# A change to a kernel

A Trainium2 kernel in raw Bass. Each change is traced through the code before it is run; then its result is given, and at the end why.

## The inputs

From the reference program:

~~~python
D_MODEL = 1024
BATCH = 1
SEQ = 1024
DEPTH = 1
N_META = 16
EPS = 1e-6
MLA_HEADS = 8
MLA_NOPE = 64
MLA_ROPE = 32
MLA_V = 64
Q_LORA = 384
KV_LORA = 256
ROPE_BASE = 10000.0
Q_BLOCK = 128
MLA_WIDTH = MLA_HEADS * MLA_V
HG_HEADS = 4
HG_DK = 128
HG_DV = 128
HG_CHUNK = 64
HG_FWIDTH = HG_HEADS * HG_DK
HG_WIDTH = HG_HEADS * HG_DV
N_GROUPS = 8
EXPERTS_PER_GROUP = 8
N_EXPERTS = N_GROUPS * EXPERTS_PER_GROUP
TOP_K = 2
D_EXPERT = 256
MOE_BLOCK = 128
IN_SIZES = (Q_LORA, KV_LORA, MLA_ROPE, HG_FWIDTH, HG_FWIDTH, HG_WIDTH, HG_WIDTH, D_MODEL, D_MODEL)
D_IN = sum(IN_SIZES)
kernel_name = 'hybrid_mla_hgrn2_hiermoe_block'
_drawn_inputs = setup_inputs
def setup_inputs(seed: int = 0) -> dict:
    key = jax.random.key(seed)
    ks = jax.random.split(key, 24)
    f32 = jnp.float32
    def nrm(k, shape, scale):
        return jax.random.normal(k, shape, f32) * scale
    def gain(k, shape):
        return 1.0 + 0.02 * jax.random.normal(k, shape, f32)
    return {
        'x': nrm(ks[0], (BATCH, SEQ, D_MODEL), 1.0),
        'meta_tokens': nrm(ks[1], (N_META, D_MODEL), 1.0),
        'attn_norm': gain(ks[2], (DEPTH, D_MODEL)),
        'w_in': nrm(ks[3], (DEPTH, D_MODEL, D_IN), D_MODEL ** -0.5),
        'q_norm': gain(ks[4], (DEPTH, Q_LORA)),
        'w_uq': nrm(ks[5], (DEPTH, Q_LORA, MLA_HEADS * (MLA_NOPE + MLA_ROPE)), Q_LORA ** -0.5),
        'kv_norm': gain(ks[6], (DEPTH, KV_LORA)),
        'w_ukv': nrm(ks[7], (DEPTH, KV_LORA, MLA_HEADS * (MLA_NOPE + MLA_V)), KV_LORA ** -0.5),
        'lb_table': nrm(ks[8], (DEPTH + 1, HG_FWIDTH), 0.5),
        'hg_norm': gain(ks[9], (DEPTH, HG_WIDTH)),
        'w_br_mla': nrm(ks[10], (DEPTH, MLA_WIDTH, D_MODEL), MLA_WIDTH ** -0.5),
        'w_br_hgrn': nrm(ks[11], (DEPTH, HG_WIDTH, D_MODEL), HG_WIDTH ** -0.5),
        'b_gate': nrm(ks[12], (DEPTH, 2, D_MODEL), 0.02),
        'w_out': nrm(ks[13], (DEPTH, D_MODEL, D_MODEL), D_MODEL ** -0.5),
        'ffn_norm': gain(ks[14], (DEPTH, D_MODEL)),
        'w_group': nrm(ks[15], (DEPTH, D_MODEL, N_GROUPS), D_MODEL ** -0.5),
        'b_group': nrm(ks[16], (DEPTH, N_GROUPS), 0.01),
        'w_route': nrm(ks[17], (DEPTH, D_MODEL, N_EXPERTS), D_MODEL ** -0.5),
        'b_route': nrm(ks[18], (DEPTH, N_EXPERTS), 0.01),
        'w1': nrm(ks[19], (DEPTH, N_EXPERTS, D_MODEL, D_EXPERT), D_MODEL ** -0.5),
        'w3': nrm(ks[20], (DEPTH, N_EXPERTS, D_MODEL, D_EXPERT), D_MODEL ** -0.5),
        'w2': nrm(ks[21], (DEPTH, N_EXPERTS, D_EXPERT, D_MODEL), D_EXPERT ** -0.5),
        'final_norm': gain(ks[22], (D_MODEL,)),
    }
def setup_inputs(seed=0):
    import zlib
    import numpy as np
    out = dict(_drawn_inputs(seed))
    spreads = {}
    factors = {'attn_norm': 3.287,
     'q_norm': 8.0,
     'kv_norm': 8.0,
     'hg_norm': 15.547,
     'b_gate': 6.649,
     'b_group': 36.88,
     'b_route': 39.944,
     'final_norm': 7.975,
     'ffn_norm': 8.0,
     'w_group': 2.729,
     'w_route': 2.915,
     'w1': 2.715}
    for name, (base, spread) in spreads.items():
        noise = np.random.default_rng([zlib.crc32(name.encode()), seed]).standard_normal(out[name].shape)
        drawn = base * np.exp(spread * noise) if base else spread * noise
        out[name] = __import__('jax').numpy.asarray(drawn.astype(out[name].dtype))
    for name, factor in factors.items():
        out[name] = (out[name] * factor).astype(out[name].dtype)
    return out
~~~

## The kernel

This version passes the check below. Parts that the changes do not touch are left out, as marked.

~~~python
from contextlib import ExitStack
import numpy as np
import concourse.bass as bass
from concourse import mybir
F32 = mybir.dt.float32
F32R = mybir.dt.float32r
I32 = mybir.dt.int32
U32 = mybir.dt.uint32
ACT = mybir.ActivationFunctionType
ALU = mybir.AluOpType
AX = mybir.AxisListType
P = 128
D = 1024
DK = D // P
SEQ = 1024
TT = SEQ // P
META = 16
NT = SEQ + META
EPS = 1e-6
QL, KVL, ROPE = 384, 256, 32
NOPE, VD, HEADS = 64, 64, 8
QH = NOPE + ROPE
HG = 4
# ... lines 24 to 31 left out
C_GM = C_HG + 512
# ... lines 33 to 46 left out
        self.eng, self.sem, self.base, self.k = eng, sem, 0, 0
# ... lines 48 to 50 left out
    def link(self, ins):
        self.mark(ins)
        self.eng.wait_ge(self.sem, self.base + self.k)
# ... lines 54 to 70 left out
        self.rope_cos, self.rope_sin = a["rope_cos"], a["rope_sin"]
# ... lines 72 to 78 left out
    def sem(name):
        made.append(nc.alloc_semaphore(name=name))
        return made[-1]
# ... lines 82 to 87 left out
def mm3(pe, out, lh, ll, rh, rl, start, stop):
    pe.matmul(out, lh, rh, start=start, stop=False)
    pe.matmul(out, lh, rl, start=False, stop=False)
    return pe.matmul(out, ll, rh, start=False, stop=stop)
def project_part(nc, g, sem):
    NCH = SEQ // CH
    NB = 2 * DK
# ... lines 95 to 105 stand in the diff
            kd, vt, ot, v = sx("h_kd", [P, NT]), sx("h_vt", [P, NT]), sx("h_ot", [P, TT, P]), sx("h_v", [P, TT + 1, P])
        ckh, ckl = sb("h_ckh", [P, 2, NT], F32R), sb("h_ckl", [P, 2, NT], F32R)
        sb("h_rest", [P, 96])
        w = [sb(f"h_w{b}", [P, DK, P]) for b in range(2)]
        wh = [sb(f"h_wh{b}", [P, DK, P], F32R) for b in range(2)]
        wl = [sb(f"h_wl{b}", [P, DK, P], F32R) for b in range(2)]
        lb_raw, lb, oml, hgain = sb("h_lb_raw", [P, 2, HG]), sb("h_lb", [P, HG]), sb("h_oml", [P, HG]), sb("h_hgain", [P, HG])
        lbd, lgain = sb("h_lbd", [P, HG]), sb("h_lgain", [P, 5])
        bias = sb("h_bias", [P, NB])
        dec = sb("h_dec", [P, NCH])
        ss, st = sb("h_ss", [P, TT]), sb("h_st", [P, 2, TT + 1])
        with ExitStack() as early:
            sx = lambda n, s: early.enter_context(nc.sbuf_tensor(n, s, F32))
            reset, sg = sx("h_reset", [P, NT]), [sx(f"h_sg{b}", [P, SEQ]) for b in range(2)]
# ... lines 120 to 122 left out
        right = lambda n, sh: g.qkv.enter_context(nc.sbuf_tensor(n, sh, F32, side="right"))
        g.QT, g.KT = right("QT", [QH, HEADS, SEQ]), right("KT", [QH, HEADS, NT])
        g.V = right("V", [P, HEADS, TT + 1, VD])
# ... lines 126 to 132 left out
        cos, sin, turned_q, kpe = f, k, lf, q
# ... lines 134 to 141 left out
        wh_ok, wl_ok, mm = sem("h_wh_ok"), sem("h_wl_ok"), sem("h_mm")
# ... lines 143 to 151 left out
        otr, on_ok, hi_ok, lo_ok, sg_ok = sem("h_otr"), sem("h_on_ok"), sem("h_hi_ok"), sem("h_lo_ok"), sem("h_sg_ok")
        sg_out = [sem(f"h_sg_out{b}") for b in range(2)]
        pp_ok = sem("h_pp_ok")
# ... lines 155 to 160 stand in the diff
        w_src = g.w_in[0].rearrange("(p j) n -> p j n", j=DK)
        q_src = g.w_uq[0].rearrange("(j p) (h c) -> p j h c", p=P, h=HEADS)
        kv_src = g.w_ukv[0].rearrange("(j p) (h c) -> p j h c", p=P, h=HEADS)
        NORM_TILES, NORM_SIZE, NORM_COLS = (range(0, 3), range(3, 5)), (QL, KVL), ([(0, 512), (512, 512)], THIRDS)
        NORM_HI, NORM_LO = (cqh, ckh), (cql, ckl)
        bank = lambda i, a=0, n=512, rows=P: g.ps[0:rows, i * 512 + a:i * 512 + a + n]
        chunked = lambda t, c=META: t[:, c:c + SEQ].rearrange("p (c t) -> p c t", t=CH)
        REAL, FULL = [(0, 512), (512, 512)], THIRDS
        turned_u = lambda n, rows: g.ps[:, (4 + 2 * (n % 2)) * 512:(6 + 2 * (n % 2)) * 512].rearrange(
# ... lines 170 to 180 stand in the diff
        at_piece = [sum(len(cols_of(m)) for m in range(J)) for J in range(len(JOBS) + 1)]
        PIECES = [(J, n) for n in range(3) for J in range(2)] + [(J, n) for J in range(2, len(JOBS)) for n in range(len(cols_of(J)))]
        spot = {piece: p for p, piece in enumerate(PIECES)}
        ended = lambda J: spot[J, len(cols_of(J)) - 1] + 1
        PER_BLOCK, LAST_BLOCK = 20, 30
        ORDER = [0, TT, 1, 2, 3, 4, 5, 6, 7]
# ... lines 187 to 190 left out
        def used(t, J):
            kind = JOBS[J][0]
            if kind == "p":
                return t[J % 2][:, :, 0:ROPE]
# ... lines 195 to 197 left out
        def piece_at(B, p):
            return PIECES[at_piece[4 * B] + p]
# ... lines 200 to 207 stand in the diff
            def load_x(n):
                rows, col = place(ORDER[n])
                if rows == META:
                    sp.dma_start(x[n][0:META, :], g.meta_tokens).then_inc(x_in[n], 16)
                else:
                    sp.dma_start(x[n], g.x[0, col - META:col - META + P, :]).then_inc(x_in[n], 16)
            def load_w(J):
                kind, r = JOBS[J]
                flat = w[J % 2][:, :, :].rearrange("p j n -> p (j n)")
# ... lines 217 to 222 stand in the diff
                    for j in range(2):
                        sp.dma_start(flat[:, j * 512:(j + 1) * 512].rearrange("p (h c) -> p h c", h=HEADS),
                                     part[:, j, :, :]).then_inc(w_in[J % 2], 16)
                else:
                    part = q_src[:, :, :, NOPE:QH] if kind == "R" else q_src[:, :, 4 * r:4 * r + 4, 0:NOPE]
                    size = HEADS * ROPE
                    for j in range(3):
                        sp.dma_start(flat[:, j * size:(j + 1) * size].rearrange("p (h c) -> p h c", h=part.shape[2]),
                                     part[:, j, :, :]).then_inc(w_in[J % 2], 16)
# ... lines 232 to 238 left out
            load_w(1)
# ... lines 240 to 243 left out
                sp.dma_start(hgain[:, :], g.hg_norm[0].rearrange("(h p) -> p h", p=P)).then_inc(cst_in, 16)
            with nc.allow_non_contiguous_dma(reason="a small bias turned once"):
# ... lines 246 to 259 stand in the diff
            for r in range(2):
                sp.wait_ge(rq_ok, r + 1)
                for c in range(4):
                    sp.dma_start(g.QT[NOPE:QH, 4 * r + c, :], rope_q[r][c * ROPE:(c + 1) * ROPE, 0:SEQ]).then_inc(rope_out, 16)
            sp.wait_ge(rope_out, 32 * HEADS)
        def gpsimd(pool):
# ... lines 266 to 277 left out
            pool.memset(reset[:, 0:1], 0.0).then_inc(cst, 1)
# ... lines 279 to 285 left out
            pool.wait_ge(g.masks, 2)
            pool.affine_select(out=g.mask[:, :], in_=g.mask[:, :], compare_op=ALU.is_ge, fill=-1e30, base=0,
# ... lines 288 to 296 stand in the diff
            def sums(n):
                rows, _ = place(ORDER[n])
# ... lines 299 to 302 left out
                act.activation(st[0:rows, 1, n:n + 1], st[0:rows, 0, n:n + 1], ACT.Sqrt, scale=1.0 / D,
                               bias=g.eps[0:rows, :]).then_inc(root_ok, 1)
            def high_u(n):
                rows, col = place(ORDER[n])
                act.wait_ge(u_tr, n + 1)
                act.activation(g.uTh[:, :, col:col + rows], turned_u(n, rows), ACT.Copy).then_inc(uh_ok, 1)
# ... lines 309 to 314 stand in the diff
                kind, r = JOBS[J]
                c, m = cols_of(J)[n]
                p = spot[J, n]
                src = bank(p % 3, 0, m)
                act.wait_ge(mm, p + 1)
                if kind == "f":
                    if r:
                        act.wait_ge(b_ok, 3 * r)
                    act.activation(f[:, c:c + m], src, ACT.Sigmoid).then_inc(sig_f, 1)
# ... lines 324 to 329 left out
                elif kind == "g":
                    act.activation(gt[r % 2][:, c:c + m], src, ACT.Sigmoid).then_inc(sig_g, 1)
                elif kind in "ck":
                    j = r if kind == "c" else 3 + r
                    if j == 1:
                        act.wait_ge(m_ok, 4 * (HG - 1) + 2)
                    act.activation(raw[j][:, c:c + m], src, ACT.Copy).then_inc(raw_ok, 1)
                elif kind == "p":
                    if n == 0:
                        act.wait_ge(m_ok, 4 * HG)
                    act.activation(kpe[0:ROPE, c:c + m], bank(p % 3, 0, m, ROPE), ACT.Copy).then_inc(pp_ok, 1)
# ... lines 341 to 347 stand in the diff
                        act.wait_ge(sg_out[0], 16 * (NB // 2))
                        act.wait_ge(sg_out[1], 16 * (NB // 2))
                    act.activation(g.V[0:rows, :, n, :], bank(p % 3, 0, 512, rows).rearrange("p (h c) -> p h c", h=HEADS),
                                   ACT.Copy).then_inc(hv_ok, 1)
                elif kind in "KN":
                    head = 2 * (n // 3) if kind == "K" else 4 * r + 2 * (n // 2)
                    for b in range(2):
                        src = g.ps[NOPE * b:NOPE * (b + 1), (p % 3) * 512:(p % 3) * 512 + m]
# ... lines 356 to 359 left out
            def root(z):
                for n, (c, m) in enumerate(NORM_COLS[z]):
                    act.wait_ge(ms_mm, 2 * z + n + 1)
                    act.activation(rt[:, c:c + m], bank(3 + n, 0, m), ACT.Sqrt, scale=1.0 / NORM_SIZE[z],
                                   bias=g.eps[:, :]).then_inc(nr_ok, 1)
            def high_n(z):
                for j in NORM_TILES[z]:
                    act.wait_ge(n_ok, j + 1)
                    act.activation(NORM_HI[z][:, j - NORM_TILES[z][0], :], raw[j][:, 0:NORM_HI[z].shape[2]],
                                   ACT.Copy).then_inc(nh_ok, 1)
# ... lines 370 to 406 left out
            for B in range(HG + 1):
                r = B - 1
                splits = first_half(B)
                for s in range(PER_BLOCK if B < HG else LAST_BLOCK):
# ... lines 411 to 431 left out
                    if s == 16:
                        if r >= 0:
                            act.wait_ge(sq_ok, TT * r + TT)
                            act.activation(ss[:, :], ss[:, :], ACT.Sqrt, scale=1.0 / P, bias=g.eps[:, :]).then_inc(rt_ok, 1)
                        if B < HG:
                            split(4 * B + 4)
                            decays(B)
                            values(B)
# ... lines 440 to 453 stand in the diff
                if JOBS[J][0] != "R":
                    for n in range(len(cols_of(J))):
# ... lines 456 to 460 left out
        def vector(dve):
            c = Steps(dve, dv)
            def scaled(n):
                rows, _ = place(ORDER[n])
# ... lines 465 to 476 left out
            def low(J):
                dve.wait_ge(wh_ok, J + 1)
                low_part = wh[J % 2][:, :, ROPE:2 * ROPE] if JOBS[J][0] == "p" else used(wl, J)
                dve.tensor_tensor(low_part, used(w, J), used(wh, J).bitcast(F32), ALU.subtract).then_inc(wl_ok, 1)
# ... lines 481 to 548 left out
            def squares_n(z):
                width = NORM_HI[z].shape[2]
                if z:
                    dve.wait_ge(ms_mm, 2)
                for j in NORM_TILES[z]:
                    dve.wait_ge(raw_ok, sum(len(cols_of(LAT + m)) for m in range(j + 1)))
                    one = raw[j][:, 0:width]
                    if j == NORM_TILES[z][0]:
                        c.link(dve.tensor_tensor(sq[:, 0:width], one, one, ALU.mult))
                    else:
                        c.link(dve.tensor_tensor(sq_part[:, 0:width], one, one, ALU.mult))
                        ins = dve.tensor_tensor(sq[:, 0:width], sq[:, 0:width], sq_part[:, 0:width], ALU.add)
                        if j == NORM_TILES[z][-1]:
                            ins.then_inc(ns_ok, 1)
                        else:
                            c.link(ins)
            def normed_n(z):
                width = NORM_HI[z].shape[2]
                dve.wait_ge(nr_ok, (2, 5)[z])
                c.link(dve.reciprocal(rt[:, 0:width], rt[:, 0:width]))
                for j in NORM_TILES[z]:
                    one = raw[j][:, 0:width]
                    ins = dve.scalar_tensor_tensor(out=one, in0=one, scalar=lgain[:, j:j + 1], in1=rt[:, 0:width],
                                                   op0=ALU.mult, op1=ALU.mult)
                    ins.then_inc(n_ok, 1)
                dve.wait_ge(n_ok, NORM_TILES[z][-1] + 1)
            def low_n(z):
                width = NORM_HI[z].shape[2]
                dve.wait_ge(ns_ok, 2)
                for j in NORM_TILES[z]:
                    dve.wait_ge(nh_ok, j + 1)
                    hi, lo = (t[z][:, j - NORM_TILES[z][0], :] for t in (NORM_HI, NORM_LO))
# ... lines 581 to 586 stand in the diff
                    dve.wait_ge(rope_in, 16 * 8)
                    dve.wait_ge(nl_ok, 2)
                src = bank(p % 3)
                at_pos = slice(META + cols.start, META + cols.stop)
                dve.wait_ge(mm, p + 1)
                c.mark(dve.stream_shuffle(out=turned_q[:, cols], in_=src, mask=SWAP))
                c.link(dve.scalar_tensor_tensor(out=rope_q[r][:, cols], in0=src, scalar=SCALE, in1=cos[:, at_pos], op0=ALU.mult,
# ... lines 594 to 597 left out
                ins = dve.tensor_tensor(rope_q[r][:, cols], rope_q[r][:, cols], turned_q[:, cols], ALU.add)
# ... lines 599 to 631 left out
            for B in range(HG + 1):
                r = B - 1
                splits = first_half(B)
                for s in range(PER_BLOCK if B < HG else LAST_BLOCK):
# ... lines 636 to 667 left out
                    if s == 16:
                        if r >= 0:
                            normed(r)
                        if B < HG:
                            decayed(B)
                    if B == HG and s in (19, 21):
                        gated_o(HG - 1, s // 2 - 9)
                    if B == HG and s in (20, 22):
                        low_o(HG - 1, s // 2 - 10)
# ... lines 677 to 690 stand in the diff
                if J == HEAD:
                    for n in range(4):
                        rotated_q(n)
                    rotated_k()
        def tensor(pe):
            def flip(n):
                rows, _ = place(ORDER[n])
# ... lines 698 to 700 left out
                for j in range(DK):
                    last = pe.transpose(turned_u(n, rows)[:, j, :], u[n % 2][0:rows, j::DK], g.ident[0:rows, 0:rows])
# ... lines 703 to 770 left out
            def sums_n(z):
                pe.wait_ge(ns_ok, z + 1)
                for n, (c, m) in enumerate(NORM_COLS[z]):
                    if z:
                        pe.wait_ge(nr_ok, 2)
                    pe.matmul(bank(3 + n, 0, m), g.ones[:, :], sq[:, c:c + m], start=True, stop=True).then_inc(ms_mm, 1)
# ... lines 777 to 862 left out
            for B in range(HG + 1):
                for s in range(PER_BLOCK if B < HG else LAST_BLOCK):
                    slot(B, s)
                    J, n = piece_at(B, s // 2)
                    if B == 0 and s < 12 and s % 2 == 0:
                        pe.wait_ge(ul_ok, NEEDS[n])
# ... lines 869 to 880 stand in the diff
                for n in range(len(cols_of(J))):
                    if J == N_TILES[1] and n == 2:
# ... lines 883 to 885 left out
def attention_part(nc, g, sem):
    with ExitStack() as ph:
        sb = lambda n, s, d=F32: ph.enter_context(nc.sbuf_tensor(n, s, d))
# ... lines 889 to 905 left out
        m_gate_in, wh_ok, wl_ok, f_mm, f_ok = sem("t_m_gate_in"), sem("t_wh_ok"), sem("t_wl_ok"), sem("t_f_mm"), sem("t_f_ok")
# ... lines 907 to 910 left out
        FILL = list(range(2, DK)) + [0, 1]
# ... lines 912 to 937 left out
            def load_w(f):
                src = br[1][:, :, FILL[f] * P:(FILL[f] + 1) * P] if f < DK else br[0][:, :, (f - DK) * P:(f - DK + 1) * P]
                sp.dma_start(g.br_w[f % 2][:, :, :], src).then_inc(w_in[f % 2], 16)
# ... lines 941 to 1014 left out
            ins.then_inc(s_mm[b], 1)
        def first_scores(pe):
# ... lines 1017 to 1022 stand in the diff
        def scalar(act):
            def copy(k, b, gi, done):
# ... lines 1025 to 1027 left out
                act.activation(PT[b][:, grp[0]:grp[-1] + 1, 0:rows(i)], turned(tbank(i, b, gi), len(grp), rows(i)),
                               ACT.Copy).then_inc(done, 1)
# ... lines 1030 to 1085 left out
            def low(k):
                n, i = steps[k]
                c0, m = out_cols(i)
                dve.wait_ge(oh_ok, k // 2 + 1)
                dve.tensor_tensor(g.omTl[:, n, c0:c0 + m], g.ps[:, O_BANK * 512:O_BANK * 512 + m],
                                  g.omTh[:, n, c0:c0 + m].bitcast(F32), ALU.subtract).then_inc(ol_ok, 1)
            def split(f):
                dve.wait_ge(wh_ok, f + 1)
                dve.tensor_tensor(g.br_wl[f % 2][:, :, :], g.br_w[f % 2][:, :, :], g.br_wh[f % 2][:, :, :].bitcast(F32),
                                  ALU.subtract).then_inc(wl_ok, 1)
# ... lines 1096 to 1152 left out
        def tensor(pe):
# ... lines 1154 to 1181 left out
            def fill(h):
                f, q, y = h // 4, h // 2 % 2, h % 2
                if q == 0 and y == 0:
                    pe.wait_ge(wl_ok, f + 1)
                if y == 0:
                    wait(pe, f_ok, h // 2)
                cols = slice(q * 512, (q + 1) * 512)
                for j in (2 * y, 2 * y + 1):
                    last = mm3(pe, fill_bank, g.br_wh[f % 2][:, j, :], g.br_wl[f % 2][:, j, :], g.ohTh[:, j, cols],
# ... lines 1191 to 1198 stand in the diff
                more = k + 1 < len(steps)
                turn(k, 0)
# ... lines 1201 to 1247 left out
    left = lambda st, n, sh, d=F32: st.enter_context(nc.sbuf_tensor(n, sh, d))
    with ExitStack() as ph:
        sem = semaphores(nc, ph)
# ... lines 1251 to 1291 left out
    w, wh, wl, wo, M = g.br_w, g.br_wh, g.br_wl, g.wo_raw, g.M
# ... lines 1293 to 1296 left out
    wh_ok, wl_ok, mm_ok, g_ok, m_ok = sem("e_wh_ok"), sem("e_wl_ok"), sem("e_mm_ok"), sem("e_g_ok"), sem("e_m_ok")
    g.m_ok, g.wol_ok, g.mm_ok = m_ok, wol_ok, mm_ok
    bank = lambda i: g.ps[:, i * 512:(i + 1) * 512]
    w_src = g.w_br_mla[0].rearrange("(j p) n -> p j n", p=P)
# ... lines 1301 to 1306 left out
    done = lambda n, q: ORDER.index((n, q)) + 1
    def sync(sp):
        def load_w(n):
            if n >= 4:
                sp.wait_ge(wl_ok, n - 3)
            sp.dma_start(w[n % 2][:, :, :], w_src[:, :, n * P:(n + 1) * P]).then_inc(w_in[n % 2], 16)
# ... lines 1313 to 1358 left out
        one = gate[n][:, cols]
# ... lines 1360 to 1381 left out
        R = GROUPS + EXPERTS
        wr, br, gT = sb("f_wr", [P, DK, R]), sb("f_br", [P, R]), sb("f_gT", [P, DK])
        st = sb("f_stat", [P, 4])
        lg, top, idx, not8, sel = (sb("f_lg", [P, R]), sb("f_top", [P, 2, 8]), sb("f_idx", [P, 2, 8], U32),
                                   sb("f_not8", [P, 8]), sb("f_sel", [P, 8, 8]))
        ex8, sc, warm = sb("f_ex8", [P, 8]), sb("f_sc", [P, 16]), sb("f_warm", [P, 1])
        V = [sb(f"f_V{b}", [P, 2, 3, EXPERTS]) for b in range(2)]
# ... lines 1389 to 1514 left out
            def split(t):
                if t == 0:
                    act.wait_ge(g.wol_ok, DK // 2)
                act.wait_ge(g.m_ok, 14 if t < 4 else 16)
                if t >= 2:
                    act.wait_ge(w_mm, 2 * (t - 2) + 2)
                act.activation(mh[t % 2][:, :, :], merged(t), ACT.Copy).then_inc(mh_ok, 1)
# ... lines 1522 to 1527 left out
            def root(t):
                act.wait_ge(ss_ok, 2 * t + 2)
                act.wait_ge(s0_ok, t + 1)
                act.activation(st[:, 3:4], st[:, 1:2], ACT.Sqrt, scale=1.0 / D, bias=st[:, 2:3]).then_inc(rt_ok, 1)
# ... lines 1532 to 1583 left out
            def low(t):
                dve.wait_ge(mh_ok, t + 1)
                dve.tensor_tensor(ml[t % 2][:, :, :], merged(t), mh[t % 2][:, :, :].bitcast(F32), ALU.subtract).then_inc(ml_ok, 1)
# ... lines 1587 to 1832 left out
        pair = [wide(3 + t // 2)[:, t % 2 * 2 * D:t % 2 * 2 * D + 2 * D].rearrange("p (c d) -> p c d", c=2) for t in range(TT)]
# ... lines 1834 to 2154 left out
def phase_experts(nc, g):
    with ExitStack() as ph:
        sem = semaphores(nc, ph)
# ... lines 2158 to 2166 left out
        def _(pool):
# ... lines 2168 to 2170 left out
        def _(act):
# ... lines 2172 to 2175 left out
        def _(dve):
# ... lines 2177 to 2179 left out
        def _(pe):
            merge[2](pe)
            first[4](pe)
            then[4](pe)
# ... lines 2184 to 2189 stand in the diff
    g.table = nc.dram_tensor("slots", [EXPERTS * SLOTS, ROWS], F32, kind="Internal").ap()
    with ExitStack() as keep:
        g.most = keep.enter_context(nc.sbuf_tensor("most", [P, 1], I32))
        g.ident = keep.enter_context(nc.sbuf_tensor("ident", [P, P], F32))
        g.ones = keep.enter_context(nc.sbuf_tensor("ones", [P, P], F32))
        g.eps = keep.enter_context(nc.sbuf_tensor("eps", [P, 1], F32))
        g.mask = keep.enter_context(nc.sbuf_tensor("mask", [P, P], F32))
        g.mask_0 = keep.enter_context(nc.sbuf_tensor("mask_0", [P, P], F32))
        g.settled = keep.enter_context(nc.semaphore("settled"))
        g.masks = keep.enter_context(nc.semaphore("masks"))
        g.ps = keep.enter_context(nc.psum_tensor("ps", [P, 8 * 512], F32))
# ... lines 2201 to 2206 stand in the diff
        g.uTh = g.uT.enter_context(nc.sbuf_tensor("uTh", [P, DK, NT], F32R, side="right"))
        g.uTl = g.uT.enter_context(nc.sbuf_tensor("uTl", [P, DK, NT], F32R, side="right"))
        with ExitStack() as g.qkv:
# ... lines 2210 to 2214 left out
        right = lambda n, sh, d=F32: late.enter_context(nc.sbuf_tensor(n, sh, d, side="right"))
# ... lines 2216 to 2234 left out
        g.src, g.dst, g.gate = right("src", [P, PAIRS], I32), right("dst", [P, PAIRS], I32), right("gate", [P, EXPERTS])
        g.rec, g.slot = right("rec", [P, TT, 2, ROWS]), right("slot", [P, TT, 2], I32)
        with ExitStack() as early:
            g.woh = early.enter_context(nc.sbuf_tensor("woh", [P, 2, DK, 512], F32R, side="right"))
            g.wol = early.enter_context(nc.sbuf_tensor("wol", [P, 2, DK, 512], F32R, side="right"))
# ... lines 2240 to 2255 left out
    cos, sin = np.cos(ang), np.sin(ang)
# ... lines 2257 to 2262 left out
    cos, sin = rotary()
# ... lines 2264 to 2271 left out
~~~

## The check

Each version is built for the chip and then run in the instruction-level simulator with its race detector on. The run must end, and the outputs must be finite and agree with the reference within bounds. A version can fail by a data race, a semaphore race, a deadlock, NaN or inf, wrong values, a read of memory that it has not written, or a refusal by the build. The simulator fills memory that was never written with NaN and refuses most reads of bytes that still belong to an earlier tile.

## Change 1, to the kernel above

~~~diff
--- before.py
+++ after.py
@@ -95,11 +95,15 @@
     with ExitStack() as ph:
         sb = lambda n, s, d=F32: ph.enter_context(nc.sbuf_tensor(n, s, d))
         with ExitStack() as early:
+            TX = early.enter_context(nc.sbuf_tensor("h_TX", [P, 4, 512], F32))
+        with ExitStack() as early:
             sx = lambda n, s: early.enter_context(nc.sbuf_tensor(n, s, F32))
             qs, ks, qd = sx("h_qs", [P, SEQ]), sx("h_ks", [P, SEQ]), sx("h_qd", [P, SEQ])
             gt = [sx(f"h_gt{b}", [P, SEQ]) for b in range(2)]
             S = sx("h_S", [P, 8, P])
         cqh, cql = sb("h_cqh", [P, 3, SEQ], F32R), sb("h_cql", [P, 3, SEQ], F32R)
+        with ExitStack() as early:
+            T2 = [early.enter_context(nc.sbuf_tensor(f"h_T2{n}", [P, 4, 512], F32R)) for n in "hl"]
         f, k, lf, bb, d1, q = (sb(f"h_{n}", [P, NT]) for n in ("f", "k", "lf", "b", "d1", "q"))
         with ExitStack() as early:
             sx = lambda n, s: early.enter_context(nc.sbuf_tensor(n, s, F32))
@@ -155,6 +159,11 @@
         raw_ok, p_ok, ns_ok, ms_mm, nr_ok, n_ok, nh_ok, nl_ok = (
             sem("h_raw_ok"), sem("h_p_ok"), sem("h_ns_ok"), sem("h_ms_mm"), sem("h_nr_ok"), sem("h_n_ok"), sem("h_nh_ok"),
             sem("h_nl_ok"))
+        bw_in = [sem(f"h_bw_in{b}") for b in range(4)]
+        bs_ok, bh_ok, bl_ok, b_mm, bc_ok, bg_ok = (sem("h_bs_ok"), sem("h_bh_ok"), sem("h_bl_ok"), sem("h_b_mm"),
+                                                   sem("h_bc_ok"), sem("h_bg_ok"))
+        tx_ok, th_ok, t_ok, oh_out, oh_in = sem("h_tx_ok"), sem("h_th_ok"), sem("h_t_ok"), sem("h_oh_out"), sem("h_oh_in")
+        g.oh_in = oh_in
         hr_ok, hv_ok, hk_ok, hn_ok, rq_ok, kpe_ok = (sem("h_hr_ok"), sem("h_hv_ok"), sem("h_hk_ok"), sem("h_hn_ok"),
                                                      sem("h_rq_ok"), sem("h_kpe_ok"))
         rope_in, rope_out = sem("h_rope_in"), sem("h_rope_out")
@@ -170,11 +179,13 @@
             "p (j t) -> p j t", j=DK)[:, :, 0:rows]
         RB, TB, AB, OB, ZB = 3, 4, 5, 6, 7
         KVB = lambda c: 4 + c
+        PLAIN, BY_BLOCKS = [0, DK, 1, DK + 1], list(range(2, DK))
+        NPL, NX, NF = len(PLAIN), len(BY_BLOCKS), 7
         JOBS = [(kind, r) for r in range(HG) for kind in "fiqg"] + [("c", n) for n in range(3)] + [("k", n) for n in range(2)] \
-            + [("p", 0)] + [("s", n) for n in range(NB)] + [("R", 0), ("V", 0), ("K", 0), ("N", 0), ("N", 1)]
+            + [("p", 0)] + [("s", n) for n in range(len(PLAIN))] + [("R", 0), ("V", 0), ("K", 0), ("N", 0), ("N", 1)]
         COL = {"f": C_HF, "i": C_HI, "q": C_HQ, "g": C_HG, "s": C_GM, "c": C_CQ, "k": C_CKV, "p": C_KPE}
         LAT, GATE = 4 * HG, 4 * HG + 6
-        HEAD = GATE + NB
+        HEAD = GATE + NPL
         PIECES_OF = {**{n: FULL for n in "fikp"}, **{n: REAL for n in "qgcs"}, "R": 2 * REAL, "V": (TT + 1) * [(0, 512)],
                      "K": 4 * FULL, "N": 2 * REAL}
         cols_of = lambda J: PIECES_OF[JOBS[J][0]]
@@ -200,8 +211,34 @@
         N_TILES = [J for J, (kind, _) in enumerate(JOBS) if kind == "N"]
         g.made, g.keys_done = mm, ended(JOBS.index(("K", 0)))
         g.heads_done = ended(N_TILES[1])
+        g.sums_ok, g.sums_all = bc_ok, 5 * NX
         g.hi_ok, g.lo_ok, g.hk_ok, g.hv_ok, g.hn_ok, g.rope_out, g.sg_out, g.low_ok, g.low_all = (
             hi_ok, lo_ok, hk_ok, hv_ok, hn_ok, rope_out, sg_out, wl_ok, len(JOBS))
+        raw_of = [w[0][:, 0:4, :], w[0][:, 4:8, :], w[1][:, 0:4, :], w[1][:, 4:8, :]]
+        W11, W12, W21, W22 = range(4)
+        two = lambda c: reset[:, c * 512:(c + 1) * 512].rearrange("p (j n) -> p j n", j=4)
+        S1, S3 = two(0), two(1)
+        U2 = d1[:, 0:512]
+        S2, S4 = raw_of[W11], raw_of[W12]
+        u_block = lambda t, i, n: t[:, 4 * i:4 * i + 4, META + 512 * n:META + 512 * (n + 1)]
+        U = {(i, n): (u_block(g.uTh, i, n), u_block(g.uTl, i, n)) for i in range(2) for n in range(2)}
+        T1, T3 = ([one[:, :, :] for one in g.T[b]] for b in range(2))
+        T2 = [one[:, :, :] for one in T2]
+        T4 = U[0, 1]
+        top, end = slice(0, 2), slice(2, 4)
+        part = lambda one, js: (one[0][:, js, :], one[1][:, js, :])
+        TXh = d1[:, 0:SEQ].rearrange("p (j n) -> p j n", j=2)
+        SUMS = [(TX[:, :, :],) + tuple(T1), (TX[:, :, :],) + tuple(T3), (TXh,) + part(T2, top), (TXh,) + part(T2, end),
+                (TXh,) + part(T4, top), (TXh,) + part(T4, end)]
+        FACTORS = [(raw_of[W11], 1.0), (raw_of[W12], 1.0), (S1, 1.0), (S2, 1.0), (S3, 1.0), (S4, 1.0), (raw_of[W22], -1.0)]
+        BLOCKS = [(U[0, 0], 0), (U[1, 0], 1), (T1, 2), (T2, 1), (T3, 3), (U[1, 1], 0), (T4, 1)]
+        NEEDS_T = {2: 1, 4: 2, 3: 4, 6: 6}
+        bbank = lambda x, i: g.ps[:, (4 * (x % 2) + i) * 512:(4 * (x % 2) + i + 1) * 512]
+        place_of = [(i + (2 if i >= NF * (NX - 1) else 0)) % 4 for i in range(NF * NX)]
+        used_by = [max([m for m in range(i) if place_of[m] == place_of[i]], default=-1) for i in range(NF * NX)]
+        splits_at = lambda i: [m for m in range(4, NF * NX) if m - (4 if m < NF * (NX - 1) else 2) == i]
+        slot_h = lambda i: wh[place_of[i] // 2][:, place_of[i] % 2 * 4:place_of[i] % 2 * 4 + 4, :]
+        slot_l = lambda i: wl[place_of[i] // 2][:, place_of[i] % 2 * 4:place_of[i] % 2 * 4 + 4, :]
         first_half = lambda B: {11: 1, 13: 2} if B == 0 else {
             2 * (at_piece[J] - at_piece[4 * B]) + 1: J for J in (range(4 * B, 4 * B + 4) if B < HG else range(LAT, GATE))}
         def sync(sp):
@@ -217,6 +254,7 @@
                 if kind == "p":
                     sp.dma_start(w[J % 2][:, :, 0:ROPE], w_src[:, :, C_KPE:C_KPE + ROPE]).then_inc(w_in[J % 2], 16)
                 elif kind in COL:
+                    r = PLAIN[r] if kind == "s" else r
                     sp.dma_start(w[J % 2][:, :, :], w_src[:, :, COL[kind] + r * P:COL[kind] + (r + 1) * P]).then_inc(w_in[J % 2], 16)
                 elif kind in "VK":
                     part = kv_src[:, :, :, NOPE:P] if kind == "V" else kv_src[:, :, :, 0:NOPE]
@@ -246,14 +284,41 @@
                 sp.dma_start(bias[:, :], g.b_gate[0].rearrange("a (j p) -> p (a j)", p=P)).then_inc(bias_in, 16)
                 sp.dma_start(lgain[:, 0:3], g.q_norm[0].rearrange("(j p) -> p j", p=P)).then_inc(bias_in, 16)
                 sp.dma_start(lgain[:, 3:5], g.kv_norm[0].rearrange("(j p) -> p j", p=P)).then_inc(bias_in, 16)
-            for J in range(2, len(JOBS)):
+            def load_block(x, b):
+                if x == 0:
+                    sp.wait_ge(wl_ok, HEAD - 1 if b in (W11, W12) else HEAD)
+                elif b == W21:
+                    sp.wait_ge(bs_ok, 4 * x)
+                else:
+                    sp.wait_ge(bl_ok, NF * (x - 1) + {W11: 4, W12: 6, W22: 7}[b])
+                col = C_GM + ((0 if b in (W11, W12) else DK) + BY_BLOCKS[x]) * P
+                j = 0 if b in (W11, W21) else 4
+                sp.dma_start(raw_of[b], w_src[:, j:j + 4, col:col + P]).then_inc(bw_in[b], 16)
+            for J in range(2, HEAD):
                 sp.wait_ge(wl_ok, J - 1)
                 load_w(J)
-                if J == HEAD - 2:
-                    sp.wait_ge(nl_ok, 2)
-                    for c in range(4):
-                        sp.dma_start(cos[c * ROPE:(c + 1) * ROPE, :], g.rope_cos).then_inc(rope_in, 16)
-                        sp.dma_start(sin[c * ROPE:(c + 1) * ROPE, :], g.rope_sin).then_inc(rope_in, 16)
+                if J == GATE:
+                    sp.wait_ge(hi_ok, 2 * HG)
+                    sp.wait_ge(lo_ok, 2 * HG)
+                    sp.dma_start(g.oh_kept[0], g.ohTh[:, :, :].bitcast(F32)).then_inc(oh_out, 16)
+                    sp.dma_start(g.oh_kept[1], g.ohTl[:, :, :].bitcast(F32)).then_inc(oh_out, 16)
+            for pair in range(NX):
+                for b in (W21, W11, W12, W22):
+                    load_block(pair, b)
+            sp.wait_ge(b_mm, NF * (NX - 1) + 4)
+            for c in range(4):
+                sp.dma_start(cos[c * ROPE:(c + 1) * ROPE, :], g.rope_cos).then_inc(rope_in, 16)
+                sp.dma_start(sin[c * ROPE:(c + 1) * ROPE, :], g.rope_sin).then_inc(rope_in, 16)
+            sp.wait_ge(bl_ok, NF * NX - 1)
+            load_w(HEAD)
+            sp.wait_ge(bl_ok, NF * NX)
+            load_w(HEAD + 1)
+            sp.wait_ge(b_mm, NF * (NX - 1) + 5)
+            sp.dma_start(g.ohTh[:, :, :].bitcast(F32), g.oh_kept[0]).then_inc(oh_in, 16)
+            sp.dma_start(g.ohTl[:, :, :].bitcast(F32), g.oh_kept[1]).then_inc(oh_in, 16)
+            for J in range(HEAD + 2, len(JOBS)):
+                sp.wait_ge(wl_ok, J - 1)
+                load_w(J)
             sp.wait_ge(kpe_ok, 1)
             for h in range(HEADS):
                 sp.dma_start(g.KT[NOPE:QH, h, :], kpe[0:ROPE, :]).then_inc(rope_out, 16)
@@ -288,9 +353,13 @@
                                pattern=[[-1, P]], channel_multiplier=1).then_inc(g.masks, 1)
             pool.affine_select(out=g.mask_0[:, :], in_=g.mask_0[:, :], compare_op=ALU.is_ge, fill=-1e30, base=META,
                                pattern=[[-1, P]], channel_multiplier=1).then_inc(g.masks, 1)
-            for n in range(NB):
+            for n, m in enumerate(PLAIN):
                 pool.wait_ge(sg_ok, 2 * n + 2)
-                pool.dma_start(g.gates[n * P:(n + 1) * P, :], sg[n % 2][:, :]).then_inc(sg_out[n % 2], 16)
+                pool.dma_start(g.gates[m * P:(m + 1) * P, :], sg[n % 2][:, :]).then_inc(sg_out[n % 2], 16)
+            for pair, n in enumerate(BY_BLOCKS):
+                for b in range(2):
+                    pool.wait_ge(bg_ok, 4 * pair + 3 + b)
+                    pool.dma_start(g.gates[b * D + n * P:b * D + (n + 1) * P, :], sg[b][:, :]).then_inc(sg_out[b], 16)
             for b in range(2):
                 pool.wait_ge(sg_out[b], 16 * (NB // 2))
         def scalar(act):
@@ -309,6 +378,8 @@
             def split(J):
                 if J >= 2:
                     act.wait_ge(mm, ended(J - 2))
+                if J == HEAD + 1:
+                    act.wait_ge(b_mm, NF * NX)
                 act.wait_ge(w_in[J % 2], loaded(J))
                 act.activation(used(wh, J), used(w, J), ACT.Copy).then_inc(wh_ok, 1)
             def piece(J, n):
@@ -341,7 +412,7 @@
                 elif kind == "s":
                     if r >= 2:
                         act.wait_ge(sg_out[r % 2], 16 * (r // 2))
-                    act.activation(sg[r % 2][:, c:c + m], src, ACT.Sigmoid, bias=bias[:, r:r + 1]).then_inc(sg_ok, 1)
+                    act.activation(sg[r % 2][:, c:c + m], src, ACT.Sigmoid, bias=bias[:, PLAIN[r]:PLAIN[r] + 1]).then_inc(sg_ok, 1)
                 elif kind == "V":
                     rows = P if n < TT else META
                     if n == 0:
@@ -440,14 +511,59 @@
                     if B == HG and s in (20, 22):
                         high_o(HG - 1, s // 2 - 10)
             piece(*piece_at(HG, LAST_BLOCK // 2 - 1))
-            for n in range(NB):
-                split(GATE + n + 1)
+            def high_t(n):
+                act.wait_ge(tx_ok, n)
+                act.activation(SUMS[n - 1][1], SUMS[n - 1][0], ACT.Copy).then_inc(th_ok, 1)
+            def high_b(i):
+                x, m = divmod(i, NF)
+                src, sign = FACTORS[m]
+                if used_by[i] >= 0:
+                    act.wait_ge(b_mm, used_by[i] + 1)
+                else:
+                    act.wait_ge(mm, ended(HEAD - 2 + place_of[i] // 2))
+                if m < 2 or m == 6:
+                    act.wait_ge(bw_in[(W11, W12)[m] if m < 2 else W22], 16 * x + 16)
+                else:
+                    act.wait_ge(bs_ok, 4 * x + {2: 1, 4: 2, 3: 3, 5: 4}[m])
+                act.activation(slot_h(i), src, ACT.Copy, scale=sign).then_inc(bh_ok, 1)
+            def opened(x, m):
+                done = {1: (0, 0, 1), 4: (1, 1, 3), 5: (0, 1, 4), 6: (1, 0, 5)}
+                if m in done:
+                    b, y, c = done[m]
+                    act.wait_ge(bc_ok, 5 * x + c)
+                    one = sg[b][:, y * 512:(y + 1) * 512]
+                    n = b * DK + BY_BLOCKS[x]
+                    act.activation(one, one, ACT.Sigmoid, bias=bias[:, n:n + 1]).then_inc(bg_ok, 1)
+            high_t(1)
+            for n in range(NPL):
+                if n + 1 < NPL:
+                    split(GATE + n + 1)
                 piece(GATE + n, 0)
-                if n in (2, 6):
-                    root(n // 4)
+                if n == 0:
+                    high_t(2)
+                if n in (1, 2):
+                    root(n - 1)
+                if n == NPL - 1:
+                    high_b(0)
+                    high_b(1)
                 piece(GATE + n, 1)
-                if n in (4, 8):
-                    high_n(n // 4 - 1)
+                if n >= 2:
+                    high_n(n - 2)
+            high_t(3)
+            high_b(2)
+            high_t(4)
+            high_b(3)
+            for pair in range(NX):
+                for m in range(NF):
+                    i = NF * pair + m
+                    if pair == 0 and m in (2, 3):
+                        high_t(m + 3)
+                    for one in splits_at(i):
+                        high_b(one)
+                    if pair == NX - 1 and m == NF - 2:
+                        act.wait_ge(b_mm, max(i for i in range(NF * NX) if place_of[i] < 2) + 1)
+                        split(HEAD)
+                    opened(pair, m)
             for J in range(HEAD, len(JOBS)):
                 if J + 1 < len(JOBS):
                     split(J + 1)
@@ -581,6 +697,74 @@
                     ins = dve.tensor_tensor(lo, raw[j][:, 0:width], hi.bitcast(F32), ALU.subtract)
                     if j == NORM_TILES[z][-1]:
                         ins.then_inc(nl_ok, 1)
+            def sum_t(n, terms):
+                x = SUMS[n - 1][0]
+                if n > 1:
+                    dve.wait_ge(t_ok, n - 1)
+                f32 = lambda one: one.bitcast(F32)
+                (_, a), (sign, b) = terms[0:2]
+                c.link(dve.tensor_tensor(x, f32(a), f32(b), ALU.add if sign > 0 else ALU.subtract))
+                for sign, one in terms[2:]:
+                    ins = dve.tensor_tensor(x, x, f32(one), ALU.add if sign > 0 else ALU.subtract)
+                    if one is terms[-1][1]:
+                        ins.then_inc(tx_ok, 1)
+                    else:
+                        c.link(ins)
+            def low_t(n):
+                x, hi, lo = SUMS[n - 1]
+                dve.wait_ge(th_ok, n)
+                dve.tensor_tensor(lo, x, hi.bitcast(F32), ALU.subtract).then_inc(t_ok, 1)
+            def minus(a, b):
+                return [(1, a[0]), (-1, b[0]), (1, a[1]), (-1, b[1])]
+            def low_b(i):
+                src, sign = FACTORS[i % NF]
+                dve.wait_ge(bh_ok, i + 1)
+                if sign > 0:
+                    dve.tensor_tensor(slot_l(i), src, slot_h(i).bitcast(F32), ALU.subtract).then_inc(bl_ok, 1)
+                else:
+                    dve.scalar_tensor_tensor(out=slot_l(i), in0=src, scalar=sign, in1=slot_h(i).bitcast(F32), op0=ALU.mult,
+                                             op1=ALU.subtract).then_inc(bl_ok, 1)
+            def sums_b(x, part):
+                if part == 0:
+                    for b in (W11, W21, W22):
+                        dve.wait_ge(bw_in[b], 16 * x + 16)
+                    dve.tensor_tensor(S1, raw_of[W21], raw_of[W22], ALU.add).then_inc(bs_ok, 1)
+                    dve.tensor_tensor(S3, raw_of[W11], raw_of[W21], ALU.subtract).then_inc(bs_ok, 1)
+                else:
+                    dve.wait_ge(bs_ok, 4 * x + 2)
+                    dve.wait_ge(bl_ok, NF * x + 2)
+                    dve.tensor_tensor(S2, S1, raw_of[W11], ALU.subtract).then_inc(bs_ok, 1)
+                    dve.wait_ge(bs_ok, 4 * x + 3)
+                    dve.tensor_tensor(S4, raw_of[W12], S2, ALU.subtract).then_inc(bs_ok, 1)
+            def gathered(x, m):
+                if m not in (1, 3, 4, 5, 6):
+                    return
+                dve.wait_ge(b_mm, NF * x + m + 1)
+                bk = lambda i: bbank(x, i)
+                left, right = slice(0, 512), slice(512, 1024)
+                if m == 1:
+                    dve.wait_ge(sg_out[0], 16 * (NPL // 2 + x))
+                    ins = dve.tensor_copy(sg[0][:, left], bk(0))
+                    c.link(ins)
+                    ins = dve.tensor_tensor(sg[0][:, left], sg[0][:, left], bk(1), ALU.add)
+                elif m == 3:
+                    dve.wait_ge(sg_out[1], 16 * (NPL // 2 + x))
+                    if x == 0:
+                        dve.wait_ge(t_ok, len(SUMS))
+                    c.link(dve.tensor_copy(U2, bk(0)))
+                    c.link(dve.tensor_tensor(U2, U2, bk(1), ALU.add))
+                    ins = dve.tensor_tensor(sg[1][:, right], U2, bk(2), ALU.add)
+                elif m == 4:
+                    dve.wait_ge(bc_ok, 5 * x + 2)
+                    dve.tensor_tensor(sg[1][:, right], sg[1][:, right], bk(3), ALU.add).then_inc(bc_ok, 1)
+                    c.link(dve.tensor_tensor(sg[0][:, right], U2, bk(2), ALU.add))
+                    c.link(dve.tensor_tensor(sg[1][:, left], U2, bk(3), ALU.add))
+                    return
+                elif m == 5:
+                    ins = dve.tensor_tensor(sg[0][:, right], sg[0][:, right], bk(0), ALU.add)
+                else:
+                    ins = dve.tensor_tensor(sg[1][:, left], sg[1][:, left], bk(1), ALU.add)
+                ins.then_inc(bc_ok, 1)
             def rotated_q(n):
                 p, r, cols = at_piece[HEAD] + n, n // 2, slice(n % 2 * 512, n % 2 * 512 + 512)
                 if n == 0:
@@ -677,14 +861,56 @@
                     if B == HG and s in (27, 29):
                         summed_p(s // 2 - 13)
             summed_p(2)
-            for n in range(NB):
-                low(GATE + n + 1)
-                if n in (0, 4):
-                    squares_n(n // 4)
-                if n in (3, 7):
-                    normed_n(n // 4)
-                if n in (5, 9):
-                    low_n(n // 4 - 1)
+            dve.wait_ge(oh_out, 32)
+            sum_t(1, minus(U[0, 1], U[0, 0]))
+            low(GATE + 1)
+            squares_n(0)
+            low_t(1)
+            sum_t(2, minus(U[1, 1], U[0, 1]))
+            for n in range(1, NPL):
+                if n + 1 < NPL:
+                    low(GATE + n + 1)
+                if n == 1:
+                    low_t(2)
+                    normed_n(0)
+                    squares_n(1)
+                elif n == 2:
+                    normed_n(1)
+                    low_n(0)
+                else:
+                    low_b(0)
+                    low_b(1)
+                    low_n(1)
+            dve.wait_ge(nl_ok, 2)
+            sum_t(3, minus(part(U[1, 1], top), part(T1, top)))
+            sums_b(0, 0)
+            sums_b(0, 1)
+            low_t(3)
+            sum_t(4, minus(part(U[1, 1], end), part(T1, end)))
+            low_b(2)
+            low_t(4)
+            low_b(3)
+            for pair in range(NX):
+                for m in range(NF):
+                    i = NF * pair + m
+                    if pair == 0 and m == 1:
+                        dve.wait_ge(mm, ended(HEAD - 1))
+                        dve.wait_ge(t_ok, 4)
+                        sum_t(5, minus(part(T2, top), part(U[1, 0], top)))
+                    elif pair == 0 and m == 2:
+                        low_t(5)
+                        sum_t(6, minus(part(T2, end), part(U[1, 0], end)))
+                    elif pair == 0 and m == 3:
+                        low_t(6)
+                    for one in splits_at(i):
+                        low_b(one)
+                    gathered(pair, m)
+                    if pair + 1 < NX and m == 4:
+                        sums_b(pair + 1, 0)
+                    if pair + 1 < NX and m == (5 if pair + 2 < NX else 6):
+                        sums_b(pair + 1, 1)
+                    if pair == NX - 1 and m == NF - 2:
+                        low(HEAD)
             for J in range(HEAD, len(JOBS)):
                 if J + 1 < len(JOBS):
                     low(J + 1)
@@ -869,12 +1095,29 @@
                     half(J, n, s % 2)
                     if B == 0 and s + 4 <= TT:
                         flip(s + 4)
-            for n in range(NB):
-                if n in (2, 6):
-                    sums_n(n // 4)
+            for n in range(NPL):
+                if n in (1, 2):
+                    sums_n(n - 1)
                 for y in range(2):
                     half(GATE + n, y, 0)
                     half(GATE + n, y, 1)
+            pe.wait_ge(nr_ok, 5)
+            pe.wait_ge(sg_ok, 2 * NPL)
+            for pair in range(NX):
+                for m in range(NF):
+                    i = NF * pair + m
+                    (hi, lo), b = BLOCKS[m]
+                    pe.wait_ge(bl_ok, i + 1)
+                    if pair == 0 and m in NEEDS_T:
+                        pe.wait_ge(t_ok, NEEDS_T[m])
+                    if m == 0 and pair >= 2:
+                        pe.wait_ge(bc_ok, 5 * (pair - 1))
+                    elif m in (3, 5, 6):
+                        pe.wait_ge(bc_ok, 5 * pair + {3: 1, 5: 2, 6: 2}[m])
+                    for j in range(4):
+                        last = mm3(pe, bbank(pair, b), slot_h(i)[:, j, :], slot_l(i)[:, j, :], hi[:, j, :], lo[:, j, :],
+                                   j == 0, j == 3)
+                    last.then_inc(b_mm, 1)
             pe.wait_ge(nl_ok, 2)
             for J in range(HEAD, len(JOBS)):
                 pe.wait_ge(wl_ok, J + 1)
@@ -1017,6 +1260,7 @@
             pe.wait_ge(g.hn_ok, HEADS)
             pe.wait_ge(g.hk_ok, 3 * HEADS)
             pe.wait_ge(g.rope_out, 32 * HEADS)
+            pe.wait_ge(g.sums_ok, g.sums_all)
             scores(pe, 0, 0)
             scores(pe, 0, 1)
         g.first_splits, g.first_expos, g.first_scores = first_splits, first_expos, first_scores
@@ -1191,8 +1435,7 @@
                                g.ohTl[:, j, cols], j == 0, j == 3)
                 if y:
                     last.then_inc(f_mm, 1)
-            pe.wait_ge(g.hi_ok, 2 * HG)
-            pe.wait_ge(g.lo_ok, 2 * HG)
+            pe.wait_ge(g.oh_in, 32)
             fill(0)
             pe.wait_ge(g.hn_ok, HEADS + HEADS // 2)
             for k, (n, i) in enumerate(steps):
@@ -2184,6 +2427,7 @@
 def program(nc, a, out):
     g = Ctx(a, out)
     g.gates = nc.dram_tensor("gates", [2 * D, SEQ], F32, kind="Internal").ap()
+    g.oh_kept = [nc.dram_tensor(f"oh_kept{n}", [P, HG, SEQ], F32, kind="Internal").ap() for n in "hl"]
     g.h = nc.dram_tensor("h_mid", [SEQ, D], F32, kind="Internal").ap()
     g.u2 = nc.dram_tensor("u_moe", [SEQ, D], F32, kind="Internal").ap()
     g.y = nc.dram_tensor("y_moe", [2 * SEQ, D], F32, kind="Internal").ap()
@@ -2201,6 +2445,8 @@
         left = lambda st, n, sh, d=F32: st.enter_context(nc.sbuf_tensor(n, sh, d))
         with ExitStack() as early:
             g.M = [left(early, f"e_M{q}", [P, DK, 512]) for q in range(2)]
+        with ExitStack() as early:
+            g.T = [[left(early, f"T{b}{n}", [P, 4, 512], F32R) for n in "hl"] for b in (1, 3)]
         oh = ExitStack()
         g.ohTh, g.ohTl = left(oh, "ohTh", [P, HG, SEQ], F32R), left(oh, "ohTl", [P, HG, SEQ], F32R)
         g.uT = ExitStack()
~~~

### Trace

1. Hunks in order.
- Allocation: `TX` (8 KiB per partition) is freed under `qs`, `ks` and so lies under the start of `cqh`. `T2` (2×8 KiB) is freed under `f, k, lf, bb`.
- New semaphores `bw_in` … `oh_in`.
- `JOBS`: 4 "s" jobs instead of `NB`=16, so LAT=16, GATE=22, HEAD=26.
- Tables: NX=6, NF=7, factor slots in `wh`/`wl`, S buffers in `reset` and `raw_of`, T4 in `U[0,1]`.
- sync: `load_block`, `oh_kept` out and in, the rope loads moved.
- gpsimd: gate stores. scalar: `high_t`, `high_b`, `opened`. vector: `sum_t`, `low_b`, `sums_b`, `gathered`. tensor: 42 products.
- attention: wait on `sums_ok` 30; `oh_in` replaces `hi_ok`/`lo_ok`. program: `oh_kept`, `g.T` under `ohTh`/`ohTl`.

2. Is the algebra right? Contraction halves are j 0-3 and 4-7; output halves are the two gates.
- T1=U12−U11, T3=U22−U12, T2=U22−T1, T4=T2−U21. S1=W21+W22, S3=W11−W21, S2=S1−W11, S4=W12−S2.
- Products m=0..6 are W11U11, W12U21, S1T1, S2T2, S3T3, S4U22, −W22T4, in banks 0,1,2,1,3,0,1.
- `gathered`: m=1 gives C11. m=3 gives U2=P(0)+P(3) and U2+P(2); m=4 adds P(4), giving C22, and writes U2+P(2) and U2+P(4). m=5 adds P(5), giving C12; m=6 adds −W22T4, giving C21.
- The `done` map names (0,0),(1,1),(0,1),(1,0) in that order, with `bc_ok` 1,3,4,5. This is Winograd's form, and the identities hold.

3. PSUM. Bank 1 is rewritten at m=3 after `bc_ok` 5x+1, and at m=6 after 5x+2; bank 0 at m=5 after 5x+2. At that count U2 has read banks 0 and 1.
- The vector reads at m=4 touch banks 2 and 3, while PE then writes only 0 and 1. The Trainium skill's PSUM page makes same-bank, same-quadrant access by two engines a collision; none is left here.
- Pair x uses banks 4(x%2)+i. Pair 2 waits `bc_ok` 5, pair 5 waits 20.
- HEAD pieces reuse banks 0-2 last read in pair 4 (count 25); PE has already waited 26 at pair 5, m=3. Bank 3-5 norms are closed by `nr_ok` 5, plain pieces by `sg_ok` 8. Scores wait for all 30.

4. Slots. For i<35 the place is i%4; 35..41 get 1,2,3,0,1,2,3.
- `used_by` gives 35→33, 36→34, 37→31, 38→32, 39→35, 40→36, 41→37. `high_b` waits `b_mm` for each; `low_b` follows `bh_ok`.
- First uses 0,1 wait `ended(24)` and 2,3 wait `ended(25)`, matching `wh[0]` and `wh[1]`.
- At the end `split(HEAD)` writes `wh[0]` after `b_mm` 40; the last place below 2 is i=39. `split(HEAD+1)` waits 42. Both close.

5. Raw buffers. W11 of x+1 waits `bl_ok` 7x+4, the low part of S2, which sits there. S4 also reads that S2, but `sums_b(x,1)` issues S4 ahead of `low_b(7x+3)` on the in-order vector queue.
- W12 waits 7x+6, W22 waits 7x+7, W21 waits `bs_ok` 4x+4: each is its last reader.
- Overwriting S1 and S3 at `m == 4` comes after lows 7x+2 and 7x+4.
- Final weights: `load_w(26)` waits 41 (S4 in `w[0]`), `load_w(27)` waits 42 (W22 in `w[1]`).

6. Does the pipeline lock? Start: vector runs `sum_t(1)`, `low(23)`, `squares_n(0)`, `low_t(1)`, `sum_t(2)`; scalar runs `high_t(1)`, `split(23)`, a piece, `high_t(2)`. Every producer precedes its consumer.
- `normed_n(0)` needs `root(0)` at scalar n=1, after PE's `sums_n(0)`, which needs only `ns_ok` 1. `squares_n(1)` then releases `sums_n(1)` at PE n=2.
- Vector's `low_b(0)` at n=3 needs W11; sync gets there on `wl_ok` 26, given by `low(25)` at n=2.
- Middle, pair x: `sums_b(x+1,0)` after m=4 needs W22(x+1), hence `low_b(7x+6)`, issued at m=2. `sums_b(x+1,1)` at m=5 needs `bl_ok` 7x+9, from `low_b(7x+8)` issued at m=4.
- Pair 4: offset two puts factor 36 at i=34, m=6, and `sums_b(5,1)` waits 37 after it; the exception `else 6` fits exactly.
- Pair 5: `split(HEAD)` needs `load_w(26)`, hence low 40, issued at i=38. No cycle is found.

7. `TX` against the norm buffers: alias lines are left out. `TX` lies within `cqh` tiles 0-1, which the old `high_n(0)` already filled while later latents were live, so `raw` for later tiles does not live there. `raw[0]` and `sq` are not shown, though an overlap is unlikely: `cqh` is written while `raw[0]` is still to be read by `low_n`.
- `cqh` is now written after `n_ok`, which vector signals after `low_t(2)`; scalar's own read is earlier.
- `T2` and `TXh` in `f..bb`, `d1`: written after `dve.wait_ge(nl_ok, 2)`, when both norms are done. T2's 16384 bytes stay below 4×4160=16640, so `d1` and `kpe` (`q`) are spared.
- The rope DMA into `f`, `k` waits `b_mm` 39, which includes the last T2 product (i=38).

8. `U2` shares `d1` with `TXh`: at x=0, m=3 vector waits `t_ok` 6. T4 over `U[0,1]` is preceded by `dve.wait_ge(mm, ended(HEAD - 1))`, so plain products have finished; sums 1 and 2 read it earlier. PE waits `t_ok` 1,2,4,6 for T1,T3,T2,T4.

9. `g.T` over `ohTh`/`ohTl`. Sync waits both counts of 2·HG, stores twice with `oh_out`, and vector waits the full 32 before `sum_t(1)`. `high_t(1)` follows through `tx_ok`. The restore waits `b_mm` 40, past T1 (i=37) and T3 (i=39); attention waits `oh_in` 32, the full count of both.
- That wait at `J == GATE` follows `load_w(GATE)`; the block's own work needs no later weight as far as the printed lines show.
- The copy is F32 on both sides through `bitcast`, so no DMA cast arises. Whether the builder accepts a bitcast restore under an F32R operand is not shown.

10. Gate output. `sg_out[b]` counts 2 plain plus 6 paired DMAs = 8 = `NB // 2`, so the old waits still hold. Stores wait `bg_ok` 4·pair+3 and +4; gate 0 is complete at the third sigmoid, gate 1 at the fourth. Overwrites wait `sg_out` 16·(2+x). Bias column b·8+n and row b·D+n·P agree.

11. Same-engine read-after-write on vector: the DRAIN is not enough by the Trainium skill's VectorE page. `c.link`, `bs_ok`, `bc_ok` 5x+2 and `tx_ok`→`th_ok` supply waits at each dependent pair.
- Operands are legal: at most one PSUM tensor per vector instruction (`sg` or `U2` with one bank), and a 512-column output per matmul. No net SBUF growth.

12. Weighing. No fault was found on the printed lines. The riskiest access is the T1/T3 write over `ohTh`/`ohTl`, closed by `dve.wait_ge(oh_out, 32)` and, on return, `sp.wait_ge(b_mm, NF * (NX - 1) + 5)`. Left-over risk lies in hidden aliases, the semaphore total and the builder's view of the restored F32R operand. The forecast is a pass.

Verdict before the run: it passes the check (chance of passing: 82 in 100).

### Result

The version passed the check.

## Why change 1 passed

A near version deadlocked:

~~~text
DeadlockException: Deadlock detected!
simulate(): machine quiescent with 47 timeline(s) still parked — deadlock:
  core 0 I-1048: parked on SemWait { wait: SyncWait { sync_type: semaphore, id: 182, ant_name: Some("h_bc_ok"), wait_mode: sem_ge_imm, wait_value: Some(25), wait_reg: None }, receive_overhead_ns: 8 }
  core 0 I-170: parked on SemWait { wait: SyncWait { sync_type: semaphore, id: 181, ant_name: Some("h_b_mm"), wait_mode: sem_ge_imm, wait_value: Some(39), wait_reg: None }, receive_overhead_ns: 0 }
[cut]
~~~

From that version to this one:

~~~diff
--- before.py
+++ after.py
@@ -908,5 +908,5 @@
                     if pair + 1 < NX and m == 4:
                         sums_b(pair + 1, 0)
-                    if pair + 1 < NX and m == 5:
+                    if pair + 1 < NX and m == (5 if pair + 2 < NX else 6):
                         sums_b(pair + 1, 1)
                     if pair == NX - 1 and m == NF - 2:
~~~

The place easiest to break is the vector queue at the end of pair 4. `sums_b(5, 1)` waits `bl_ok` `NF * x + 2` = 37, the count that `low_b(36)` gives on the same queue. From factor 35 on, `splits_at` uses offset 2, so factor 36 falls at i=34, which is pair 4, m=6. In earlier pairs the needed factor 7x+8 falls at i=7x+4, m=4, so m=5 is late enough. The line `m == (5 if pair + 2 < NX else 6)` moves the last call behind `low_b(36)`.

The near version called it at m=5 in pair 4 too. There only `low_b(35)` had been issued, so `bl_ok` stops at 36 and the vector queue blocks itself. `gathered(4, 5)` had left `bc_ok` at 24, and `gathered(4, 6)` never runs: I-1048 waits `h_bc_ok` 25, the value `opened(4, 6)` needs. The tensor queue finishes i=35 and stops at `bl_ok` 37, so `b_mm` stays at 36: I-170 waits 39, which is the wait before the rope loads. The message prints no engine names, so these matches rest on the values.

The rule comes from the code: an in-order queue must not wait on a count that its own later instruction gives.

The trace in hindsight. One clause was false, without harm: step 5 says of W12, W22 and W21 "each is its last reader", but `bs_ok` 4x+4 is given by S4, which does not read W21. W21 is last read by S3, at 4x+2, so that wait is later than it needs to be and still safe. Step 6 decided it: "Pair 4: offset two puts factor 36 at i=34, m=6, and `sums_b(5,1)` waits 37 after it". Recounted, 36−2=34=7·4+6 and 7·5+2=37, so the exception is what prevents the deadlock.

Step 7 rested on left-out lines for what shares memory with `TX` and for where `raw` and `sq` lie. Step 9 left the `bitcast` restore under an F32R operand open. The passing run settles these, and the semaphore total named in step 12, for the build and simulator; it settles nothing for a chip.

To carry over. When a software pipeline changes its prefetch distance for the last trip, recompute for that trip which iteration issues each producer, and check that no wait on the same in-order queue stands ahead of it.
